# A change to a kernel

A Trainium2 kernel in Tile. Each change is traced through the code before it is run; then its result is given, and at the end why.

## The inputs

From the reference program:

~~~python
D_MODEL = 1024
BATCH = 1
SEQ = 256
DEPTH = 1
POOL_WINDOWS = (2, 4, 8, 16)
POOL_GROUPS = 4
POOL_GC = 64
POOL_W = POOL_GROUPS * POOL_GC
M_HEADS = 4
M_DH = 64
M_W = M_HEADS * M_DH
M_CONV = 4
M_CHUNK = 128
A_HEADS = 8
A_DH = 64
A_W = A_HEADS * A_DH
MOBA_BLOCK = 256
MOBA_TOPK = 3
Q_BLOCK = 128
MIX_W = POOL_W + M_W + A_W
OFF_MQK = POOL_W
OFF_MV = OFF_MQK + 2 * M_W
OFF_MO = OFF_MV + M_W
OFF_MI = OFF_MO + M_W
OFF_MF = OFF_MI + M_HEADS
OFF_A = OFF_MF + M_HEADS
IN_W = OFF_A + 3 * A_W
D_FF = 2816
FFN_CONV = 3
EPS = 1e-6
DEPTH_2 = 2
N_MIXERS = 3
REL_BUCKETS = 32
REL_EXACT = REL_BUCKETS // 2
REL_MAX_DIST = 128
ATTN_HEADS = 16
HEAD_DIM = D_MODEL // ATTN_HEADS
NSA_KV_HEADS = 4
NSA_QPG = ATTN_HEADS // NSA_KV_HEADS
CMP_STRIDE = 16
CMP_LEN = 2 * CMP_STRIDE
CMP_HIDDEN = 2 * HEAD_DIM
SEL_BLOCK = 64
SEL_COUNT = 16
NSA_WINDOW = 512
NSA_QBLOCK = 64
NSA_IN = ATTN_HEADS * HEAD_DIM + 6 * NSA_KV_HEADS * HEAD_DIM + 3 * ATTN_HEADS
HGRN_HEADS = 8
HGRN_CHUNK = 64
def setup_inputs(seed=0):
    out = dict(first_inputs(seed))
    for name, value in second_inputs(seed + 1).items():
        if name != "x":
            out[name + "_2"] = value
    return out
def setup_inputs(seed=0):
    import zlib
    import numpy as np
    out = dict(_drawn_inputs(seed))
    spreads = {}
    factors = {'ln1_g': 3.637,
     'm_b_i': 64.0,
     'm_norm_g': 8.0,
     'a_q_g': 8.0,
     'a_k_g': 8.0,
     'ln2_g': 4.077,
     'nsa_cmp_pos_2': 3.972,
     'hgrn_norm_gain_2': 25.229,
     'hgrn_lb_2': 3.053}
    for name, (base, spread) in spreads.items():
        noise = np.random.default_rng([zlib.crc32(name.encode()), seed]).standard_normal(out[name].shape)
        drawn = base * np.exp(spread * noise) if base else spread * noise
        out[name] = __import__('jax').numpy.asarray(drawn.astype(out[name].dtype))
    for name, factor in factors.items():
        out[name] = (out[name] * factor).astype(out[name].dtype)
    return out
~~~

## The kernel

This version passes the check below. Parts that the changes do not touch are left out, as marked.

~~~python
import math
import numpy as np
import concourse.bass as bass
import concourse.tile as tile
from concourse import mybir
F32 = mybir.dt.float32
F32R = mybir.dt.float32r
U32 = mybir.dt.uint32
AF = mybir.ActivationFunctionType
ALU = mybir.AluOpType
AX = mybir.AxisListType
PSUM = bass.MemoryType.PSUM
P = 128
S = 256
D = 1024
DFF = 2816
NEG = -1e30
ALPHA = 4.0 ** 0.25
PRI = 200
NH = 3
def _bucket(dist):
    n = np.maximum(dist, 0)
    nf = np.maximum(n, 1).astype(np.float64)
    large = 16 + np.floor(np.log(nf / 16.0) / math.log(8.0) * 16.0 + 1e-9).astype(np.int64)
    return np.where(n < 16, n, np.minimum(large, 31))
_CONST = {}
def _add(name, a):
    a = np.asarray(a, np.float32)
    full = np.zeros((P, int(np.prod(a.shape[1:]))), np.float32)
    full[: a.shape[0]] = a.reshape(a.shape[0], -1)
    _CONST[name] = full
def _make_constants():
    i = np.arange(P)
    _add("ident", np.eye(P))
    _add("mask1", np.concatenate([np.zeros((P, P)), np.where(i[None, :] <= i[:, None], 0.0, NEG)], axis=1))
    _add("cmaskT", np.where(i[:, None] <= i[None, :], 0.0, NEG))
# ... lines 37 to 58 left out
_COFF = {}
_CARR = []
# ... lines 61 to 65 left out
    _CARR.append(np.concatenate([_CONST[n] for n in _names], axis=1))
def kern(tc, A, out, upto=99, dbg=None):
    nc = tc.nc
    from contextlib import ExitStack
    ctx = ExitStack()
    with ctx:
        _kern(ctx, tc, nc, A, out, upto, dbg)
def _kern(ctx, tc, nc, A, out, upto, dbg):
    V, ACT, PE, POOL = nc.vector, nc.scalar, nc.tensor, nc.gpsimd
    cp = ctx.enter_context(tc.tile_pool(name="cp", bufs=1))
    wp = ctx.enter_context(tc.tile_pool(name="wp", bufs=4))
    xp = ctx.enter_context(tc.tile_pool(name="xp", bufs=2))
    pp = ctx.enter_context(tc.tile_pool(name="pp", bufs=4, space=PSUM))
    _n = [0]
    def nm(s):
        _n[0] += 1
        return f"{s}_{_n[0]}"
    def new_x(rms=False):
        t = xp.tile([P, D + 1], F32, tag="x", bufs=3, name=nm("x"))
        if rms:
            POOL.memset(t[:, D : D + 1], 32.0 * 1e-6 ** 0.5)
        return t
    x0 = []
    def load_x(tt):
        x0.append(new_x(True))
        nc.sync.dma_start(x0[tt][:, :D], A["x"][tt * P : (tt + 1) * P, :])
    load_x(0)
    cst = {0: cp.tile([P, P], F32, name="ident")}
    nc.sync.dma_start(cst[0], A["consts0"])
    def load_consts(i, pool, **kw):
        cst[i] = pool.tile([P, _CARR[i].shape[1]], F32, name=nm("cst"), **kw)
        nc.sync.dma_start(cst[i], A[f"consts{i}"])
    def C(name, rows=P):
        i, o, w = _COFF[name]
        return cst[i][:rows, o : o + w]
    units, held_units = [], set()
    def unit(kind, ap, shape):
        units.append((kind, ap, shape))
    def a_units(w, c0, n, kind="A"):
        for j in range(n):
            unit(kind, w[:, c0 + 256 * j : c0 + 256 * j + 256].rearrange("(k p) c -> p k c", p=P), [8, 256])
    def b_units(w, js):
        for j in js:
            unit("D", w[256 * j : 256 * j + 256, :].rearrange("(k p) c -> p k c", p=P), [2, 1024])
    def narrow(w, c0, n):
        unit("n", w[:, c0 : c0 + n].rearrange("(k p) c -> p k c", p=P), [8, n])
    def ffn_units(wg, cg, wu, cu, wd, nh=NH):
        for j in range(11):
            a_units(wg, cg + 256 * j, 1, "A" if j else "B")
            a_units(wu, cu + 256 * j, 1, "A" if j else "B")
            if j:
                if j > 11 - nh:
                    held_units.add(len(units))
                b_units(wd, [j - 1])
        held_units.add(len(units))
        b_units(wd, [10])
    pool_halves = set()
    def on_pool(a, step=1):
        pool_halves.update(range(2 * a, 2 * len(units), step))
    W = A["w_in"]
# ... lines 126 to 135 left out
    for li in range(2):
        ffn_units(A["ffn1_w_gate_2"][li], 0, A["ffn1_w_up_2"][li], 0, A["ffn1_w_down_2"][li])
        if li == 0:
            W = A["nsa_w_in_2"]
# ... lines 140 to 150 left out
        else:
            W = A["hgrn_w_in_2"]
# ... lines 153 to 159 left out
    PF, SP = 3, 5
    nxt = [0]
    hold = [None, 0]
    def load(i):
        if i >= len(units) or i in raws:
            return
        kind, ap, shape = units[i]
        t = wp.tile([P] + shape, F32, tag="raw", bufs=3, name=nm("raw"))
        if kind == "c":
            for lh in range(2):
                nc.sync.dma_start(t[64 * lh : 64 * lh + 64],
                                  A["nsa_cmp_w1_2"][ap, lh * 16 : lh * 16 + 16].rearrange("l d e -> d l e"))
        elif i < 2:
            for c in range(2):
                nc.sync.dma_start(t[:, 4 * c : 4 * c + 4], ap[:, 4 * c : 4 * c + 4])
        else:
            nc.sync.dma_start(t, ap)
        raws[i] = t
    def do_split(j):
# ... lines 179 to 183 left out
        raw = raws[i]
# ... lines 185 to 192 left out
        if kind == "n":
            w = wp.tile([P, h, 2, shape[1]], F32R, tag="hi", bufs=6, name=nm("hi"))
# ... lines 195 to 198 left out
        hi = pool.tile([P] + shape, F32R, tag="hi", bufs=b, name=nm("hi"))
        lo = pool.tile([P] + shape, F32R, tag=f"lo{c}", bufs=b // 2, name=nm("lo"))
# ... lines 201 to 203 left out
    def get():
        j = nxt[0]
        nxt[0] += 1
        for i in range(j // 2, j // 2 + PF + 1):
            load(i)
        for n in range(j, j + SP + 1):
            do_split(n)
        r = halves[j]
        halves[j] = None
        return r
    ident = C("ident")
    vecs = {}
    def load_vecs(parts):
        r0 = 0
        st = xp.tile([P, P], F32, tag="vst", bufs=1, name=nm("vst"))
# ... lines 219 to 223 left out
        ps = pp.tile([P, 512], F32, tag="acc1", bufs=2, name=nm("vps"))
        PE.transpose(ps[:, :P], st, ident)
        vt = cp.tile([P, n], F32, name=nm("vec"))
        V.tensor_copy(vt, ps[:, :n])
        r0 = 0
        for name, a in parts:
            vecs[name] = vt[:, r0 : r0 + a.shape[0]]
            r0 += a.shape[0]
    def all_vecs():
        load_vecs(
            [
                ("pool_scale", A["pool_scale"].rearrange("o (c p) -> (o c) p", p=P)),
                ("m_conv", A["m_conv"].rearrange("j (c p) -> (j c) p", p=P)),
                ("aqg", A["a_q_g2"]),
                ("akg", A["a_k_g2"]),
                ("lb", A["hgrn_lb_2"].rearrange("i (c p) -> (i c) p", p=P)),
            ]
        )
        for j in range(3):
            load_vecs([(f"ffn_conv{j}", A["ffn_conv"][j : j + 1].rearrange("o (c p) -> (o c) p", p=P))])
    def row_bc(ap, n, tag, bufs=1, pool=None):
        t = (pool or xp).tile([P, n], F32, tag=tag, bufs=bufs, name=nm("bc"))
        nc.sync.dma_start(t, ap.partition_broadcast(P))
        return t
    def psa():
        return pp.tile([P, 512], F32, tag="a", bufs=2, name=nm("psa"))
    def psb():
        return pp.tile([P, 512], F32, tag="b", bufs=2, name=nm("psb"))
    def psS(n="psS"):
        return pp.tile([P, 512], F32, tag="acc0", bufs=2, name=nm(n))
    def psT(n="psT"):
        return pp.tile([P, 512], F32, tag="acc1", bufs=2, name=nm(n))
    def v4(ps):
        return ps.rearrange("p (t s c) -> p t s c", t=2, s=2)
    def run(g):
        while True:
            try:
                next(g)
            except StopIteration as e:
                return e.value
    def drive(bulk, chains, n):
        for _ in bulk:
            for c in chains:
                for _ in range(n):
                    next(c, None)
    def end(*chains):
        chains = list(chains)
        while chains:
            chains = [c for c in chains if next(c, chains) is not chains]
    def gA(XT, alloc=None):
        r = []
        for c in range(2):
            hi, lo = get()
            ps = (alloc or psa)()
            r.append(ps)
            for k in range(8):
                PE.matmul(ps, hi[:, k, :], XT[:, k].rearrange("p t s c -> p (t s c)"), start=(k == 0), stop=False)
                PE.matmul(v4(ps)[:, :, 1, :], lo[:, k, :], XT[:, k, :, 0, :], start=False, stop=(k == 7))
            yield
        return r
    def mmA(XT, alloc=None):
        return run(gA(XT, alloc))
    def mmB_first(XT):
        ws, banks = [], [psa(), psa()]
        r = [[b[:, 256 * n : 256 * n + 256] for b in banks] for n in range(2)]
        for tt in range(2):
            for n in range(4):
                if tt == 0:
                    ws.append(get())
                hi, lo = ws[n]
                o = r[n // 2][tt]
                for k in range(4):
                    K = 4 * (n % 2) + k
                    PE.matmul(o, XT[:, K, tt, 0, :], hi[:, k, :], start=(K == 0), stop=False)
                    PE.matmul(o, XT[:, K, tt, 0, :], lo[:, k, :], start=False, stop=False)
                for k in range(4):
                    K = 4 * (n % 2) + k
                    PE.matmul(o, XT[:, K, tt, 1, :], hi[:, k, :], start=False, stop=(K == 7))
        return r
    def evA(pool, ps, scale=None, tag="z", bufs=None, out=None):
        z = out if out is not None else pool.tile([P, 2, 256], F32, tag=tag, name=nm("z"), **({} if bufs is None else {"bufs": bufs}))
        for c in range(2):
            s = pool.tile([P, 2, P], F32, tag="evs", bufs=2, name=nm("evs"))
            p4 = v4(ps[c])
            zc = z[:, c].rearrange("p (t c) -> p t c", t=2)
            if scale is None:
                ACT.activation(s, p4[:, :, 1, :], AF.Copy)
                V.tensor_tensor(zc, p4[:, :, 0, :], s, ALU.add)
            else:
                ACT.activation(s, p4[:, :, 1, :], AF.Copy, scale=scale)
                V.scalar_tensor_tensor(zc, p4[:, :, 0, :], scale, s, ALU.mult, ALU.add)
        return z
    def gB(XT):
        r = [psa(), psa()]
        for kh in range(2):
            hi, lo = get()
            n = hi.shape[2]
            for tt in range(2):
                for k in range(4):
                    K = 4 * kh + k
                    o = r[tt][:, :n]
                    PE.matmul(o, XT[:, K, tt, 0, :], hi[:, k, :], start=(K == 0), stop=False)
                    PE.matmul(o, XT[:, K, tt, 0, :], lo[:, k, :], start=False, stop=False)
                    PE.matmul(o, XT[:, K, tt, 1, :], hi[:, k, :], start=False, stop=(K == 7))
            yield
        return r
    def mmN(XT, n, pool, tag, bufs=1):
        pr = psa()
        for kh in range(2):
            w, _ = get()
            for k in range(4):
                K = 4 * kh + k
                PE.matmul(pr[: 2 * n], w[:, k].rearrange("p s c -> p (s c)"), XT[:, K].rearrange("p t s c -> p (t s c)"),
                          start=(K == 0), stop=(K == 7))
        r = pool.tile([2 * n, 2, 2, P], F32, tag=tag, bufs=bufs, name=nm("nr"))
        ACT.activation(r, v4(pr[: 2 * n]), AF.Copy)
        ps = psa()
        for tt in range(2):
            for s in range(2):
                PE.matmul(ps[:, n * tt : n * tt + n], r[:, tt, s, :], C(f"two{n}", 2 * n), start=(s == 0), stop=(s == 1))
        return ps[:, : 2 * n].rearrange("p (t c) -> p t c", t=2)
    def mmD(acc, H, k, w, tts, first, last, hfs=(0, 1)):
        hi, lo = w
        for tt in tts:
            for hf in hfs:
                cs = slice(hf * 512, (hf + 1) * 512)
                o = acc[tt][hf]
                PE.matmul(o, H[:, k, tt, 0, :], hi[:, 0, cs], start=first, stop=False)
                PE.matmul(o, H[:, k, tt, 0, :], lo[:, 0, cs], start=False, stop=False)
                PE.matmul(o, H[:, k, tt, 1, :], hi[:, 0, cs], start=False, stop=last)
    def new_acc(tt):
        return [(psS, psT)[tt]("acc") for _ in range(2)]
    def newXT():
        return xp.tile([P, 8, 2, 2, P], F32R, tag="XT", bufs=2, name=nm("XT"))
    def split_to(hi, lo, src):
        ACT.activation(hi, src, AF.Copy)
        V.tensor_tensor(lo, src, hi.bitcast(F32), ALU.subtract)
    def split_T(XT, k, z):
        split_to(XT[:, k, :, 0, :], XT[:, k, :, 1, :], z.rearrange("p (t c) -> p t c", t=2))
    def to_XT(XT, tt, x, k0=0, nk=8):
        for q in range(0, nk, 4):
            w = min(4, nk - q)
            ps = psb()
            for j in range(w):
                PE.transpose(ps[:, j * P : (j + 1) * P], x[:, (q + j) * P : (q + j + 1) * P], ident)
            ks = slice(k0 + q, k0 + q + w)
            split_to(XT[:, ks, tt, 0, :], XT[:, ks, tt, 1, :], ps[:, : w * P].rearrange("p (a b) -> p a b", a=w))
    mhalf = cp.tile([P, 16], F32, name="mhalf")
    V.memset(mhalf, -0.5)
    ACT.activation(cp.tile([P, 1], F32, name="warm"), mhalf[:, 0:1], AF.Square)
    def rsqrt(src, n, eps):
        r = xp.tile([P, 16], F32, tag="rsr", bufs=4, name=nm("rsr"))
        if eps:
            v = xp.tile([P, 16], F32, tag="rsv", bufs=4, name=nm("rsv"))
            POOL.tensor_scalar(v[:, :n], src, float(eps), None, ALU.add)
            src = v[:, :n]
        POOL.tensor_tensor(r[:, :n], src, mhalf[:, :n], ALU.pow)
        return r[:, :n]
    def rms_tile(tt, x, g, XT):
        ss = xp.tile([P, 1], F32, tag="ss", bufs=4, name=nm("ss"))
        y = xp.tile([P, D + 1], F32, tag="r", bufs=2, name=nm("r"))
        ACT.activation(y, x, AF.Square, scale=1.0 / 32, accum_out=ss)
        rs = rsqrt(ss, 1, 0)
        for hf in range(2):
            cs = slice(hf * 512, (hf + 1) * 512)
            V.scalar_tensor_tensor(y[:, cs], x[:, cs], rs, g[:, cs], ALU.mult, ALU.mult)
        to_XT(XT, tt, y[:, :D])
    def load_gb(g, b):
        t = xp.tile([P, 2, D], F32, tag="gb", bufs=1, name=nm("gb"))
        nc.sync.dma_start(t[:, 0, :], g.partition_broadcast(P))
        if b is not None:
            nc.sync.dma_start(t[:, 1, :], b.partition_broadcast(P))
        return t
    def ln_tile(tt, x, acc, gb, XT, final=False):
        y = new_x()
        r = xp.tile([P, D + 1], F32, tag="r", bufs=2, name=nm("r"))
        st = xp.tile([P, 4], F32, tag="st", bufs=4, name=nm("st"))
        for hf in range(2):
            cs = slice(hf * 512, (hf + 1) * 512)
            V.scalar_tensor_tensor(r[:, cs], x[:, cs], ALPHA, acc[hf], ALU.mult, ALU.add, accum_out=st[:, hf : hf + 1])
        V.tensor_scalar(st[:, 2:3], st[:, 0:1], st[:, 1:2], 1.0 / (32 * D), ALU.add, ALU.mult)
        V.tensor_scalar(r[:, D : D + 1], st[:, 2:3], 32.0, 32.0 * 1e-5 ** 0.5, ALU.mult, ALU.add)
        V.tensor_scalar(st[:, 3:4], st[:, 2:3], 32.0, None, ALU.mult)
        jk = xp.tile([P, D + 1], mybir.dt.bfloat16, tag="jk", bufs=1, name=nm("jk"))
        var = xp.tile([P, 1], F32, tag="ss", bufs=4, name=nm("var"))
        ACT.activation(jk, r, AF.Square, bias=st[:, 2:3], scale=-1.0 / 32, accum_out=var)
        rs = rsqrt(var, 1, 0)
        for hf in range(2):
            cs = slice(hf * 512, (hf + 1) * 512)
            V.scalar_tensor_tensor(y[:, cs], r[:, cs], st[:, 3:4], gb[:, 0, cs], ALU.subtract, ALU.mult)
        for hf in range(2):
            cs = slice(hf * 512, (hf + 1) * 512)
            V.scalar_tensor_tensor(y[:, cs], y[:, cs], rs, gb[:, 1, cs], ALU.mult, ALU.add)
        if final:
            nc.sync.dma_start(out[tt * P : (tt + 1) * P, :], y[:, :D])
        else:
            to_XT(XT, tt, y)
        return y
    def add_tile(tt, x, acc):
        y = new_x(True)
        for hf in range(2):
            cs = slice(hf * 512, (hf + 1) * 512)
            V.tensor_tensor(y[:, cs], acc[hf], x[:, cs], ALU.add)
        return y
    def ffn(XT, conv, half, finish):
        with tc.tile_pool(name=nm("ff"), bufs=2) as fp:
            nh = 2 if conv else NH
            hold[:] = fp, 2 * nh
            pend, held = None, []
            def conv_z(z, c0):
                y = fp.tile([P, 2, 256], F32, tag="cy", bufs=2, name=nm("cy"))
                for c in range(2):
                    w = [vecs[f"ffn_conv{j}"][:, c0 + c : c0 + c + 1] for j in range(3)]
                    V.tensor_scalar(y[:, c], z[:, c], w[2], None, ALU.mult)
                    V.scalar_tensor_tensor(y[:, c, 1:], z[:, c, :-1], w[1], y[:, c, 1:], ALU.mult, ALU.add)
                    V.scalar_tensor_tensor(y[:, c, 2:], z[:, c, :-2], w[0], y[:, c, 2:], ALU.mult, ALU.add)
                return y
            def z_of(pool, ps, c0):
                return conv_z(evA(pool, ps, tag="cz", bufs=2), c0) if conv else evA(pool, ps)
            def turn(src):
                pt = psa()
                for tt in range(2):
                    for c in range(2):
                        PE.transpose(pt[:, 256 * c + 128 * tt : 256 * c + 128 * tt + 128], src[:, tt, c * P : (c + 1) * P], ident)
                return pt.rearrange("p (c t) -> p c t", c=2)
            def times(h, a, b):
                if half:
                    V.scalar_tensor_tensor(h, a, 0.5, b, ALU.mult, ALU.mult)
                else:
                    V.tensor_tensor(h, a, b, ALU.mult)
            for j in range(11):
                sg = fp.tile([P, 2, 256], F32, tag="sg", name=nm("sg"))
# ... lines 456 to 458 left out
                if j == 0 and conv:
                    zs = []
                    for n, ps in enumerate((pg, pu)):
                        zt = fp.tile([P, 2, 256], F32, tag="cz", bufs=2, name=nm("zt"))
                        for tt in range(2):
                            ACT.activation(zt[:, tt], ps[tt][:, 0:256], AF.Copy)
                        zs.append(conv_z(turn(zt), 22 * n))
                    ACT.activation(sg, zs[0], AF.Silu)
                    times(h, sg, zs[1])
                elif j == 0:
# ... lines 469 to 471 left out
                    h = turn(sg)
                else:
                    zg = z_of(fp, mmA(XT), 2 * j)
                    ACT.activation(sg, zg, AF.Silu)
                    times(h, sg, z_of(fp, mmA(XT, psb), 22 + 2 * j))
                H = fp.tile([P, 2, 2, 2, P], F32R, tag="H", bufs=3, name=nm("H"))
                split_to(H[:, :, :, 0, :], H[:, :, :, 1, :], h.rearrange("p c (t x) -> p c t x", t=2))
                if j == 1:
                    acc = [new_acc(0), new_acc(1)]
                if j:
                    for c in range(2):
                        if j <= 11 - nh:
                            mmD(acc, pend, c, get(), (0, 1), j == 1 and c == 0, False)
                        else:
                            held.append((pend, c, get()))
                pend = H
            held += [(pend, c, get()) for c in range(2)]
            for tt in range(2):
                for hfs in ((0,), (1,)) if tt else ((0, 1),):
                    for n, (h, c, w) in enumerate(held):
                        mmD(acc, h, c, w, (tt,), False, n == len(held) - 1, hfs)
                finish(tt, acc[tt])
    def first_mix(XT, MT, W):
        with tc.tile_pool(name="m1", bufs=1) as mp:
            d = {}
            def sm(n="sm"):
                return mp.tile([P, 2, 4], F32, tag=nm("sm"), name=nm(n))
            def qk_m():
                pv, po = mmB_first(XT)
                d["va"] = va = mp.tile([P, 2, 4, 65], F32, name="va")
                POOL.memset(va, 1.0)
                d["so"] = so = mp.tile([P, 2, 256], F32, name="so")
# ... lines 504 to 510 left out
                for u in range(2):
                    z = evA(mp, (yield from gA(XT)), tag="t2", bufs=4)
                    y = mp.tile([P, 2, 256], F32, tag="t2", bufs=4, name=nm("my"))
# ... lines 514 to 518 left out
                    q = mp.tile([P, 2, 256], F32, tag=f"mT{u}", name=nm("mT"))
                    ACT.activation(q, y, AF.Silu)
                    if u == 1:
                        V.tensor_scalar(q, q, 0.125, None, ALU.mult)
                    mT.append(q)
                d["qT"], d["kT"] = mT
            def bulk_m():
                d["gt"] = gt = mp.tile([P, 2, 8], F32, name="gt")
                bif = row_bc(A["m_bif"], 8, "bif", pool=mp)
                V.tensor_tensor(gt, mmN(XT, 8, mp, "t2", 4), bif[:, None, :].broadcast_to([P, 2, 8]), ALU.add)
                yield
            def bulk_p():
                ps = yield from gA(XT)
                d["zp"] = zp = mp.tile([P, 2, 272], F32, tag="zp", name="zp")
                POOL.memset(zp[:, :, 0:16], 0.0)
                evA(mp, ps, out=zp[:, :, 16:272])
            def bulk_a(u):
                d["zq", u] = zq = evA(mp, (yield from gA(XT)), tag="zq", bufs=2)
                sq = mp.tile([P, 2, 256], F32, tag="t2", bufs=4, name=nm("asq"))
# ... lines 538 to 544 left out
                ss = mp.tile([P, 2, 8], F32, tag="ass", bufs=2, name=nm("ass"))
                V.tensor_copy(ss[:, 0, :], pq[:, 0:8])
                kn = mp.tile([P, 2, 4, 64], F32, tag="kn", bufs=1, name=nm("kn"))
                ks = mp.tile([P, 2, 4, 64], F32, tag="ks", bufs=1, name=nm("ks"))
# ... lines 549 to 555 left out
                d["rq", u] = rq = mp.tile([P, 8], F32, tag="rq", bufs=2, name=nm("rq"))
                V.tensor_scalar(rq, rs[:, 0:8], 0.125, None, ALU.mult)
                d["kn", u] = kn = mp.tile([P, 8, 64], F32, tag="kn", bufs=1, name=nm("kn"))
                V.tensor_tensor(kn, ks.rearrange("p t h d -> p (t h) d"), rs[:, 8:16, None].broadcast_to([P, 8, 64]), ALU.mult)
                d["vv", u] = vv = mp.tile([P, 2, 256], F32, tag="vv", bufs=2, name=nm("vv"))
                for tt in range(2):
                    ACT.activation(vv[:, tt], pv[tt][:, 0:256], AF.Copy)
            def mlstm():
# ... lines 564 to 586 left out
                er = mp.tile([4, 4, P], F32, tag="t2", bufs=4, name="er")
                V.tensor_copy(er, pr[0:4, :].rearrange("p (a b) -> p a b", a=4))
                yield
                mr = mp.tile([4, 2, P], F32, name="mr")
                rr = mp.tile([4, 4, P], F32, name="rr")
                for tt in range(2):
                    V.tensor_tensor_scan(mr[:, tt, :], er[:, tt, :], er[:, tt, :], -3e38, ALU.max, ALU.max)
                m1 = mp.tile([4, 1], F32, name="m1c")
# ... lines 595 to 603 left out
                rc = mp.tile([P, 4, 4], F32, name="rcol")
# ... lines 605 to 610 left out
                DT = mp.tile([P, 4, 2, P], F32, name="DT")
# ... lines 612 to 631 left out
                wk = mp.tile([P, 4], F32, name="wk")
# ... lines 633 to 638 left out
                kw = mp.tile([P, 4, 64], F32, name="kw")
# ... lines 640 to 646 left out
                cs_ = mp.tile([P, 2, 130], F32, name="cst1")
                V.tensor_copy(cs_, pcs[:, 0:260].rearrange("p (a b) -> p a b", a=2))
                yield
                aa = mp.tile([P, 4], F32, name="aa")
# ... lines 651 to 655 left out
                nd = mp.tile([P, 2, 4, 65], F32, name="nd")
# ... lines 657 to 675 left out
                dm = mp.tile([P, 8], F32, name="dm")
# ... lines 677 to 679 left out
                hc = mp.tile([P, 8, 64], F32, name="hc")
                V.tensor_tensor(hc, n8[:, :, 0:64], dm[:, :, None].broadcast_to([P, 8, 64]), ALU.mult)
                yield
                sq = mp.tile([P, 8, 64], F32, tag="t2", bufs=4, name="hsq")
                ACT.activation(sq, hc, AF.Square, scale=0.125)
                ss = mp.tile([P, 8], F32, tag="hss", bufs=2, name=nm("hss"))
# ... lines 686 to 693 left out
            def pooling():
                zp, rcc = d["zp"], C("rc").rearrange("p (a b) -> p a b", a=2)
                s2, s4 = [mp.tile([P, 2, 272], F32, tag="L", bufs=2, name=nm("sw")) for _ in range(2)]
                s8 = mp.tile([P, 272], F32, tag="LT", bufs=2, name="s8")
                dd = mp.tile([P, 2, 256], F32, tag="t2", bufs=4, name="dd")
# ... lines 699 to 710 left out
                po = mp.tile([P, 2, 256], F32, tag="t2", bufs=4, name="po")
# ... lines 712 to 717 left out
            def att(u):
                zq, kn, rq, vv = [d[n, u] for n in ("zq", "kn", "rq", "vv")]
                kT2 = mp.tile([P, 2, 256], F32, tag="kT2", bufs=2, name=nm("kT2"))
# ... lines 721 to 727 left out
                oo = mp.tile([P, 2, 4, 64], F32, tag="oo", bufs=1, name=nm("oo"))
                Ls, lls = [], []
                def scores(hp):
                    L = mp.tile([P, 2, 384], F32, tag="L", bufs=2, name=nm("L"))
                    mx = mp.tile([P, 2, 2], F32, tag="mx", bufs=2, name=nm("mx"))
                    ll = mp.tile([P, 2, 2], F32, tag="ll", bufs=2, name=nm("ll"))
                    Ls.append(L)
                    lls.append(ll)
                    for i in range(2):
# ... lines 737 to 745 left out
                        nb = mp.tile([P, 2], F32, tag="nb", bufs=2, name=nm("nb"))
# ... lines 747 to 753 left out
                def values(hp):
                    L, ll = Ls[hp], lls[hp]
                    V.reciprocal(ll, ll)
                    LT = mp.tile([P, 2, 384], F32, tag="LT", bufs=2, name=nm("LT"))
# ... lines 758 to 785 left out
            wpl = mp.tile([P, 2, P], F32, name="wpl")
# ... lines 787 to 791 left out
            gqk = mp.tile([P, 1], F32, name="gqk")
# ... lines 793 to 795 left out
            M = mlstm()
# ... lines 797 to 807 left out
    def nsa_mix(XT, MT, W):
        with tc.tile_pool(name="m2", bufs=1) as mp:
            d, biases = {}, {}
            load_consts(3, mp, tag="E", bufs=3)
            def load_bias(i):
                if i < 8:
                    b = mp.tile([P, 2, 384], F32, tag="bias", bufs=3, name=nm("bias"))
                    nc.sync.dma_start(b, toep[2 * i : 2 * i + 2].rearrange("h p j -> p h j"))
                    biases[i] = b
            for i in range(3):
                load_bias(i)
            pos = mp.tile([P, 2, 32], F32, name="posT")
            pst = mp.tile([64, 64], F32, tag="pcx", bufs=1, name="pst")
            nc.sync.dma_start(pst, A["nsa_cmp_pos_2"])
            w2 = mp.tile([P, 2, 2, 64], F32, tag="E", bufs=3, name="cw2")
# ... lines 823 to 825 left out
            def blocks():
# ... lines 827 to 835 left out
                for kv in range(2):
                    z = evA(mp, (yield from gA(XT)), tag="zq", bufs=2)
                    blk = mp.tile([P, 16, 2, 2, 15], F32, tag="QS", bufs=2, name=nm("blk"))
# ... lines 839 to 845 left out
            def hidden(kv):
                ph = psS()
                for l in range(16):
                    if l % 8 == 0:
                        w1, _ = get()
                    PE.matmul(ph[:, 0:60], w1[:, l % 8, :], d["blk"][kv][:, l].rearrange("p c r n -> p (c r n)"),
                              start=(l == 0), stop=(l == 15))
                d["hid", kv] = hid = mp.tile([P, 4, 16], F32, tag=f"hid{kv}", name=nm("hid"))
                V.memset(hid, 0.0)
                ACT.activation(hid[:, :, 0:15], ph[:, 0:60].rearrange("p (g n) -> p g n", g=4), AF.Gelu_apprx_tanh)
            kc = mp.tile([P, 4, 2, 16], F32, name="kc")
            vblk = mp.tile([P, 4, 4, 64], F32, name="vblk")
            def compressed():
# ... lines 859 to 866 left out
                hrep = mp.tile([P, 4, 4, 32], F32, tag="T", bufs=2, name="hrep")
# ... lines 868 to 879 left out
            KH = mp.tile([P, 4, 2, 256], F32R, name="KH")
            KL = mp.tile([P, 4, 2, 256], F32R, name="KL")
            def keys(br):
                z = evA(mp, (yield from gA(XT)), tag="zq", bufs=2)
                for r in range(2):
                    rs = slice(64 * r, 64 * r + 64)
                    for o in (r, 1 - r):
                        ACT.activation(KH[64 * o : 64 * o + 64, r::2, br, :], z[rs], AF.Copy)
                        V.tensor_tensor(KL[64 * o : 64 * o + 64, r::2, br, :], z[rs], KH[rs, r::2, br, :].bitcast(F32), ALU.subtract)
            vv = [mp.tile([P, 2, 256], F32, name=f"v{br}") for br in range(2)]
            gate = mp.tile([P, 2, 16, 3], F32, name="gate")
            gc = mp.tile([P, 2, 16], F32, name="gc")
            def gates():
                ACT.activation(gate, mmN(XT, 48, mp, "wo").rearrange("p t (h b) -> p t h b", b=3), AF.Sigmoid)
                V.tensor_scalar(gc[:, 1, :], gate[:, 0, :, 0], C("cvalid"), None, ALU.mult)
                V.tensor_copy(gc[:, 0, :], gate[:, 1, :, 0])
                yield
            def bulk_q(u):
                d["zq", u] = evA(mp, (yield from gA(XT)), scale=0.125, tag="zq", bufs=2)
            def group(u):
                zq = d["zq", u]
                QS = mp.tile([P, 2, 2, 256], F32R, tag="QS", bufs=2, name=nm("QS"))
# ... lines 902 to 906 left out
                oo = mp.tile([P, 2, 4, 64], F32, tag="oo", bufs=1, name=nm("oo"))
                Es, lls, pos_ = {}, {}, {}
                def logits():
# ... lines 910 to 915 left out
                    d["lc"] = lc = mp.tile([P, 8, 15], F32, tag="lc", bufs=1, name=nm("lc"))
                    d["mc"] = mc = mp.tile([P, 8], F32, tag="mc", bufs=2, name=nm("mc"))
# ... lines 918 to 926 left out
                def weights():
# ... lines 928 to 932 left out
                    pcx = mp.tile([P, 2, 4, 32], F32, tag="pcx", bufs=1, name=nm("pcx"))
# ... lines 934 to 939 left out
                    d["pcT"] = pcT = mp.tile([P, 2, P], F32, tag="pcT", bufs=1, name=nm("pcT"))
                    ACT.activation(pcT, pt[:, 0:256].rearrange("p (a b) -> p a b", a=2), AF.Copy)
                def first():
                    pc = psb().rearrange("p (t c) -> p t c", t=2)
                    for tt in range(2):
                        PE.matmul(pc[:, tt, 0:256], d["pcT"][:, tt, :], vblk[:, u].rearrange("p a b -> p (a b)"), start=True, stop=True)
                    ACT.activation(oo, pc.rearrange("p t (h d) -> p t h d", d=64), AF.Copy)
                def scores(j):
                    if j % 2 == 0:
                        lls[j // 2] = mp.tile([P, 2, 2, 2], F32, tag="ll", bufs=4, name=nm("ll"))
# ... lines 950 to 955 left out
                    E = mp.tile([P, 768], F32, tag="E", bufs=3, name=nm("E"))
                    E0 = E[:, 0:256].rearrange("p (b s) -> p b s", b=2)
                    E1 = E[:, 256:768].rearrange("p (b s) -> p b s", b=2)
                    mx = mp.tile([P, 4], F32, tag="mx", bufs=4, name=nm("mx"))
# ... lines 960 to 974 left out
                def turned(j):
# ... lines 976 to 983 left out
                    T = mp.tile([P, 6, P], F32, tag="T", bufs=2, name=nm("T"))
# ... lines 985 to 987 left out
                def values(j):
# ... lines 989 to 999 left out
                    if j % 2 == 1:
# ... lines 1001 to 1003 left out
                        w = mp.tile([P, 2, 2, 2, 64], F32, tag="wo", bufs=1, name=nm("wo"))
# ... lines 1005 to 1042 left out
    def hgrn_mix(XT, MT, W):
        with tc.tile_pool(name="m3", bufs=1) as mp:
            load_consts(4, mp)
            lbv = vecs["lb"].rearrange("p (i h) -> p i h", i=2)
            lm = mp.tile([P, 8], F32, name="lm")
            e = mp.tile([P, 2, 8], F32, name="lbe")
# ... lines 1049 to 1054 left out
            lb = mp.tile([P, 8], F32, name="lb")
            V.tensor_tensor(lb, e[:, 0], e[:, 1], ALU.add)
            V.tensor_tensor(lb, lb, e[:, 0], ALU.subtract)
            om = mp.tile([P, 8], F32, name="om")
# ... lines 1059 to 1061 left out
            for n in range(2):
                t = mp.tile([P, 2, 2, P], F32, name=f"AT{n}")
# ... lines 1064 to 1067 left out
            def gv(pg, pv):
                gz = mp.tile([P, 2, 2, P], F32, tag="gz", bufs=2, name=nm("gz"))
                vv = mp.tile([P, 2, 256], F32, tag="vv", bufs=2, name=nm("vv"))
                for tt in range(2):
                    g = pg[tt][:, 0:256].rearrange("p (c d) -> p c d", c=2)
                    ACT.activation(gz[:, tt], g, AF.Sigmoid)
                    V.tensor_tensor(gz[:, tt], gz[:, tt], g, ALU.mult)
                    ACT.activation(vv[:, tt], pv[tt][:, 0:256], AF.Copy)
                g3 = gz.rearrange("p t c d -> p (t c) d")
                POOL.tensor_tensor(g3, g3, hg[:, None, :].broadcast_to([P, 4, P]), ALU.mult)
                return gz, vv
            def bulk(u):
# ... lines 1080 to 1083 left out
                ff = mp.tile([P, 2, 256], F32, tag="ff", bufs=2, name=nm("ff"))
                kk = mp.tile([P, 2, 256], F32, tag="kk", bufs=2, name=nm("kk"))
# ... lines 1086 to 1092 left out
                qq = mp.tile([P, 2, 256], F32, tag="qq", bufs=2, name=nm("qq"))
# ... lines 1094 to 1099 left out
            def heads(u):
                ff, kk, qq, gz, vv = d[u]
                AT = ATs[u % 2]
# ... lines 1103 to 1107 left out
                qe = mp.tile([P, 2, 256], F32, tag="qe", bufs=2, name=nm("qe"))
# ... lines 1109 to 1113 left out
                for n, m in enumerate((1, 2, 4, 8, 16, 32, 64)):
# ... lines 1115 to 1126 left out
                    nt = mp.tile([P, 2, 2 * nb], F32, tag=f"tot{m}", bufs=1, name=nm("tot"))
# ... lines 1128 to 1137 left out
                A1 = mp.tile([P, 2, P], F32, tag="A1", bufs=2, name=nm("A1"))
# ... lines 1139 to 1146 left out
                ss = mp.tile([P, 4], F32, tag="oss", bufs=2, name=nm("oss"))
                jk = mp.tile([P, P], F32, tag="jk", bufs=1, name=nm("jk"))
# ... lines 1149 to 1153 left out
                oo = mp.tile([P, 2, 256], F32, tag="oo", bufs=2, name=nm("oo"))
                for tt in range(2):
                    for c in range(2):
                        V.scalar_tensor_tensor(oo[:, tt, c * P : (c + 1) * P], po[:, tt, c * P : (c + 1) * P],
                                               rs[:, 2 * tt + c : 2 * tt + c + 1], gz[:, tt, c, :], ALU.mult, ALU.mult)
                    to_XT(MT, tt, oo[:, tt], 2 * u, 2)
                    yield
            run(bulk(0))
            prev = []
            for u in range(4):
                g = heads(u)
                if u < 3:
                    drive(bulk(u + 1), prev + [g], 2)
                    end(*prev, g)
                else:
                    drive(W.early(), [g], 1)
                    end(g)
    class Out:
        def __init__(self, MT):
            self.MT = MT
        def early(self):
            self.acc = [[psa(), psa()], None]
            ws = []
            for n in range(6):
                ws.append(get())
                mmD(self.acc, self.MT, n, ws[n], (0,), n == 0, False)
                yield
            self.acc[1] = [psS("acc"), psS("acc")]
            for n in range(6):
                mmD(self.acc, self.MT, n, ws[n], (1,), n == 0, False)
                yield
        def last(self, finish):
            ws = [get(), get()]
            for tt in range(2):
                for hf in range(2):
                    for n in range(2):
                        mmD(self.acc, self.MT, 6 + n, ws[n], (tt,), False, n == 1, (hf,))
                finish(tt, self.acc[tt])
    g1 = load_gb(A["ln1_g"], None)
# ... lines 1193 to 1195 left out
    XT = newXT()
    for tt in range(2):
# ... lines 1198 to 1203 left out
    def load_bias_consts(mp):
        cst[1] = mp.tile([P, 768], F32, tag="LT", bufs=2, name="cst1")
        POOL.dma_start(cst[1][0:33, 0:512], A["consts1"][0:33])
        rb = mp.tile([33, 16], F32, name="rb")
        V.memset(rb, 1.0)
        POOL.dma_start(rb[0:32], A["rel_bias_2"])
        return rb
    def relative_bias(mp, rb):
        prv = psT()
        PE.matmul(prv[0:16], rb, C("oh", 33), start=True, stop=True)
        rv = mp.tile([P, 768], F32, tag="L", bufs=2, name="rv")
        V.tensor_copy(rv[0:16, 0:512], prv[0:16])
        POOL.dma_start(scr, rv[0:16, 0:512])
    def bias_tiles():
        sa = scr[:, :]
        i = POOL.dma_start(toep, bass.AP(tensor=sa.tensor, offset=sa.offset + 127, ap=[[512, 16], [-1, P], [1, 384]]))
        tc.keep_in_program_order(i)
    x = list(x0)
    def done(n):
        if upto == n:
            for tt in range(2):
                nc.sync.dma_start(out[tt * P : (tt + 1) * P, :], x[tt][:, :D])
        return upto == n
    MT = newXT()
    W = Out(MT)
    first_mix(XT, MT, W)
    if dbg is not None and upto == 0:
        t = xp.tile([P, 8, 512], F32, name="dbgt")
# ... lines 1232 to 1234 left out
    XT = newXT()
    XTn = [XT]
    def fin_a(tt, acc):
        with tc.high_priority(offset=PRI):
            x[tt] = add_tile(tt, x[tt], acc)
            rms_tile(tt, x[tt], g2[:, 0, :], XTn[0])
    W.last(fin_a)
    if done(1):
        return
    bias_tiles()
    XTn = [newXT()]
    def fin_b(tt, acc):
        with tc.high_priority(offset=PRI):
            x[tt] = add_tile(tt, x[tt], acc)
            to_XT(XTn[0], tt, x[tt])
    ffn(XT, True, False, fin_b)
    if done(2):
        return
    n = 3
    for li in range(2):
        gb = load_gb(A["ln_gain_2"][li, 0:1], A["ln_bias_2"][li, 0:1])
        XT, XTn = XTn[0], [newXT()]
        def fin(tt, acc):
            with tc.high_priority(offset=PRI):
                x[tt] = ln_tile(tt, x[tt], acc, gb, XTn[0])
        ffn(XT, False, True, fin)
        if done(n):
            return
        n += 1
        gb = load_gb(A["ln_gain_2"][li, 1:2], A["ln_bias_2"][li, 1:2])
        XT, MT = XTn[0], newXT()
        W = Out(MT)
        (nsa_mix if li == 0 else hgrn_mix)(XT, MT, W)
        XTn = [newXT()]
        W.last(fin)
        if done(n):
            return
        n += 1
        gb = load_gb(A["ln_gain_2"][li, 2:3], A["ln_bias_2"][li, 2:3])
        XT, XTn = XTn[0], [newXT() if li == 0 else None]
        if li == 1:
            def fin(tt, acc):
                with tc.high_priority(offset=PRI):
                    ln_tile(tt, x[tt], acc, gb, None, final=True)
        ffn(XT, False, True, fin)
        if done(n):
            return
        n += 1
_OUT = ((256, 1024), "float32")
# ... lines 1284 to 1303 left out
def kernel(**inputs):
    import concourse.bacc as _bacc
    from concourse.bass_utils import run_bass_kernel_spmd as _run
    nc = _bacc.Bacc("TRN2", target_bir_lowering=False, num_devices=1)
    arrays, args = {}, {}
    for name, a in _layout(inputs).items():
        arrays[f"in_{name}_dram"] = a
        args[name] = nc.dram_tensor(f"in_{name}_dram", a.shape, mybir.dt.from_np(a.dtype), kind="ExternalInput").ap()
    out = nc.dram_tensor("out_0_dram", _OUT[0], mybir.dt.from_np(np.dtype(_OUT[1])), kind="ExternalOutput").ap()
# ... lines 1313 to 1317 left out
~~~

## The check

Each version is built for the chip and then run in the instruction-level simulator with its race detector on. The run must end, and the outputs must be finite and agree with the reference within bounds. A version can fail by a data race, a semaphore race, a deadlock, NaN or inf, wrong values, a read of memory that it has not written, or a refusal by the build. The simulator fills memory that was never written with NaN and refuses most reads of bytes that still belong to an earlier tile. Tile gives a tile its slot at its first write; tiles of one tag take their slots in the order in which the code first writes them, while other ready work may be reordered; a deadlock over slots is found when the kernel is built.

## Change 1, to the kernel above

~~~diff
--- before.py
+++ after.py
@@ -18,6 +18,7 @@
 ALPHA = 4.0 ** 0.25
 PRI = 200
 NH = 3
+LNNS = (4900, 4500)
 def _bucket(dist):
     n = np.maximum(dist, 0)
     nf = np.maximum(n, 1).astype(np.float64)
@@ -253,6 +254,18 @@
         return pp.tile([P, 512], F32, tag="acc0", bufs=2, name=nm(n))
     def psT(n="psT"):
         return pp.tile([P, 512], F32, tag="acc1", bufs=2, name=nm(n))
+    later = []
+    def behind(ns, ins):
+        later.append([ns, ins])
+    def bulk_mm(o, l, r, start, stop, ns=107):
+        i = PE.matmul(o, l, r, start=start, stop=stop)
+        for e in list(later):
+            e[0] -= ns
+            if e[0] <= 0:
+                later.remove(e)
+                for t in e[1]:
+                    tc.add_manual_dep(t.ins, i.ins.name,
+                                      mybir.DependencyInfo(mybir.DependencyClass.NoSync, mybir.DependencyReason.DATA))
     def v4(ps):
         return ps.rearrange("p (t s c) -> p t s c", t=2, s=2)
     def run(g):
@@ -277,8 +290,8 @@
             ps = (alloc or psa)()
             r.append(ps)
             for k in range(8):
-                PE.matmul(ps, hi[:, k, :], XT[:, k].rearrange("p t s c -> p (t s c)"), start=(k == 0), stop=False)
-                PE.matmul(v4(ps)[:, :, 1, :], lo[:, k, :], XT[:, k, :, 0, :], start=False, stop=(k == 7))
+                bulk_mm(ps, hi[:, k, :], XT[:, k].rearrange("p t s c -> p (t s c)"), k == 0, False, 213)
+                bulk_mm(v4(ps)[:, :, 1, :], lo[:, k, :], XT[:, k, :, 0, :], False, k == 7)
             yield
         return r
     def mmA(XT, alloc=None):
@@ -294,11 +307,11 @@
                 o = r[n // 2][tt]
                 for k in range(4):
                     K = 4 * (n % 2) + k
-                    PE.matmul(o, XT[:, K, tt, 0, :], hi[:, k, :], start=(K == 0), stop=False)
-                    PE.matmul(o, XT[:, K, tt, 0, :], lo[:, k, :], start=False, stop=False)
+                    bulk_mm(o, XT[:, K, tt, 0, :], hi[:, k, :], K == 0, False)
+                    bulk_mm(o, XT[:, K, tt, 0, :], lo[:, k, :], False, False)
                 for k in range(4):
                     K = 4 * (n % 2) + k
-                    PE.matmul(o, XT[:, K, tt, 1, :], hi[:, k, :], start=False, stop=(K == 7))
+                    bulk_mm(o, XT[:, K, tt, 1, :], hi[:, k, :], False, K == 7)
         return r
     def evA(pool, ps, scale=None, tag="z", bufs=None, out=None):
         z = out if out is not None else pool.tile([P, 2, 256], F32, tag=tag, name=nm("z"), **({} if bufs is None else {"bufs": bufs}))
@@ -322,9 +335,9 @@
                 for k in range(4):
                     K = 4 * kh + k
                     o = r[tt][:, :n]
-                    PE.matmul(o, XT[:, K, tt, 0, :], hi[:, k, :], start=(K == 0), stop=False)
-                    PE.matmul(o, XT[:, K, tt, 0, :], lo[:, k, :], start=False, stop=False)
-                    PE.matmul(o, XT[:, K, tt, 1, :], hi[:, k, :], start=False, stop=(K == 7))
+                    bulk_mm(o, XT[:, K, tt, 0, :], hi[:, k, :], K == 0, False)
+                    bulk_mm(o, XT[:, K, tt, 0, :], lo[:, k, :], False, False)
+                    bulk_mm(o, XT[:, K, tt, 1, :], hi[:, k, :], False, K == 7)
             yield
         return r
     def mmN(XT, n, pool, tag, bufs=1):
@@ -348,9 +361,9 @@
             for hf in hfs:
                 cs = slice(hf * 512, (hf + 1) * 512)
                 o = acc[tt][hf]
-                PE.matmul(o, H[:, k, tt, 0, :], hi[:, 0, cs], start=first, stop=False)
-                PE.matmul(o, H[:, k, tt, 0, :], lo[:, 0, cs], start=False, stop=False)
-                PE.matmul(o, H[:, k, tt, 1, :], hi[:, 0, cs], start=False, stop=last)
+                bulk_mm(o, H[:, k, tt, 0, :], hi[:, 0, cs], first, False, 213)
+                bulk_mm(o, H[:, k, tt, 0, :], lo[:, 0, cs], False, False, 213)
+                bulk_mm(o, H[:, k, tt, 1, :], hi[:, 0, cs], False, last, 213)
     def new_acc(tt):
         return [(psS, psT)[tt]("acc") for _ in range(2)]
     def newXT():
@@ -360,12 +373,13 @@
         V.tensor_tensor(lo, src, hi.bitcast(F32), ALU.subtract)
     def split_T(XT, k, z):
         split_to(XT[:, k, :, 0, :], XT[:, k, :, 1, :], z.rearrange("p (t c) -> p t c", t=2))
-    def to_XT(XT, tt, x, k0=0, nk=8):
+    def to_XT(XT, tt, x, k0=0, nk=8, ns=0):
         for q in range(0, nk, 4):
             w = min(4, nk - q)
             ps = psb()
-            for j in range(w):
-                PE.transpose(ps[:, j * P : (j + 1) * P], x[:, (q + j) * P : (q + j + 1) * P], ident)
+            ts = [PE.transpose(ps[:, j * P : (j + 1) * P], x[:, (q + j) * P : (q + j + 1) * P], ident) for j in range(w)]
+            if ns:
+                behind(ns + 150 * q, ts)
             ks = slice(k0 + q, k0 + q + w)
             split_to(XT[:, ks, tt, 0, :], XT[:, ks, tt, 1, :], ps[:, : w * P].rearrange("p (a b) -> p a b", a=w))
     mhalf = cp.tile([P, 16], F32, name="mhalf")
@@ -394,7 +408,7 @@
         if b is not None:
             nc.sync.dma_start(t[:, 1, :], b.partition_broadcast(P))
         return t
-    def ln_tile(tt, x, acc, gb, XT, final=False):
+    def ln_tile(tt, x, acc, gb, XT, final=False, ns=0):
         y = new_x()
         r = xp.tile([P, D + 1], F32, tag="r", bufs=2, name=nm("r"))
         st = xp.tile([P, 4], F32, tag="st", bufs=4, name=nm("st"))
@@ -417,7 +431,7 @@
         if final:
             nc.sync.dma_start(out[tt * P : (tt + 1) * P, :], y[:, :D])
         else:
-            to_XT(XT, tt, y)
+            to_XT(XT, tt, y, ns=ns)
         return y
     def add_tile(tt, x, acc):
         y = new_x(True)
@@ -490,7 +504,7 @@
                 for hfs in ((0,), (1,)) if tt else ((0, 1),):
                     for n, (h, c, w) in enumerate(held):
                         mmD(acc, h, c, w, (tt,), False, n == len(held) - 1, hfs)
-                finish(tt, acc[tt])
+                finish(tt, acc[tt], LNNS[tt])
     def first_mix(XT, MT, W):
         with tc.tile_pool(name="m1", bufs=1) as mp:
             d = {}
@@ -1188,7 +1202,7 @@
                 for hf in range(2):
                     for n in range(2):
                         mmD(self.acc, self.MT, 6 + n, ws[n], (tt,), False, n == 1, (hf,))
-                finish(tt, self.acc[tt])
+                finish(tt, self.acc[tt], LNNS[1] if tt else 0)
     g1 = load_gb(A["ln1_g"], None)
     load(0)
     load_x(1)
@@ -1234,7 +1248,7 @@
     g2 = load_gb(A["ln2_g"], None)
     XT = newXT()
     XTn = [XT]
-    def fin_a(tt, acc):
+    def fin_a(tt, acc, ns):
         with tc.high_priority(offset=PRI):
             x[tt] = add_tile(tt, x[tt], acc)
             rms_tile(tt, x[tt], g2[:, 0, :], XTn[0])
@@ -1243,7 +1257,7 @@
         return
     bias_tiles()
     XTn = [newXT()]
-    def fin_b(tt, acc):
+    def fin_b(tt, acc, ns):
         with tc.high_priority(offset=PRI):
             x[tt] = add_tile(tt, x[tt], acc)
             to_XT(XTn[0], tt, x[tt])
@@ -1254,9 +1268,9 @@
     for li in range(2):
         gb = load_gb(A["ln_gain_2"][li, 0:1], A["ln_bias_2"][li, 0:1])
         XT, XTn = XTn[0], [newXT()]
-        def fin(tt, acc):
+        def fin(tt, acc, ns):
             with tc.high_priority(offset=PRI):
-                x[tt] = ln_tile(tt, x[tt], acc, gb, XTn[0])
+                x[tt] = ln_tile(tt, x[tt], acc, gb, XTn[0], ns=ns)
         ffn(XT, False, True, fin)
         if done(n):
             return
@@ -1273,7 +1287,7 @@
         gb = load_gb(A["ln_gain_2"][li, 2:3], A["ln_bias_2"][li, 2:3])
         XT, XTn = XTn[0], [newXT() if li == 0 else None]
         if li == 1:
-            def fin(tt, acc):
+            def fin(tt, acc, ns):
                 with tc.high_priority(offset=PRI):
                     ln_tile(tt, x[tt], acc, gb, None, final=True)
         ffn(XT, False, True, fin)
~~~

### Trace

1. Hunks in order.
- `LNNS = (4900, 4500)`: a module constant.
- `later`, `behind`, `bulk_mm`: a list of pending transposes, and a matmul wrapper that counts `ns` down and then calls `tc.add_manual_dep`.
- `gA`, `mmB_first`, `gB`, `mmD`: each `PE.matmul` becomes `bulk_mm`, touching the same PSUM banks (tags a, b, acc0, acc1).
- `to_XT`: collects its transposes in `ts` and registers them when `ns` is nonzero; tag b and XT as before.
- `ln_tile`: passes `ns` on.
- `ffn` and `Out.last`: call `finish` with a third argument.
- `fin_a`, `fin_b` and both `fin`: accept `ns`.
No tile, tag, shape or semaphore is added.

2. Are the matmuls the same? In `gA` the first call passes `k == 0, False, 213` as start, stop, ns; the old form was `start=(k == 0), stop=False`. The second passes `False, k == 7`. `mmB_first` passes `K == 0, False`, then `False, False`, then `False, K == 7`. `gB` matches the same way, and `mmD` passes `first, False`, `False, False`, `False, last`. Every flag equals its old one, so the accumulation groups are unchanged.

3. Do all calls match their signatures? `finish(tt, acc[tt], LNNS[tt])` and `finish(tt, self.acc[tt], LNNS[1] if tt else 0)` reach `fin_a`, `fin_b`, `fin` and the final `fin`, all of which now take three arguments. The call in `heads`, `to_XT(MT, tt, oo[:, tt], 2 * u, 2)`, keeps `ns=0`. `rms_tile` calls `to_XT` without ns. `later` is defined in `_kern` before any use and is only mutated, so no rebinding is needed. The loop walks `list(later)`, so removal is safe.

4. What does an edge do? The transpose `t.ins` is the first argument and the later matmul's name the second. The evident meaning is that the transpose is scheduled after the matmul, although it was traced before it. Both are TensorE instructions. The Trainium skill's TensorE page states that MATMULs start and complete in program order, and a transpose there is a MATMUL with transpose mode on, so a NoSync edge within that queue gives a real order. Data waits from transpose to `split_to` still come from tracking. The danger is a cycle: a matmul that needs XT data made by the very transposes placed behind it. If the direction were the opposite, the edge would agree with trace order and could not form one.

5. First case: `ffn` with `fin`, tt = 0. The two `to_XT` groups register 4900 and 4900 + 150*4 = 5500. Which bulk matmuls follow? With `nh = 3`, `j <= 8` goes straight to `mmD`, j = 9 and 10 put 4 entries in `held`, and the tail adds 2, so there are 6. For tt = 1 the code runs two hf passes of 6 entries and 3 matmuls: 36 matmuls at 213.
- 23*213 = 4899 leaves 1, so the 24th fires the first group.
- 26*213 = 5538, so the 26th fires the second.
Both fall inside the 36. Those matmuls read `H`, `hi`, `lo` held earlier and write `acc[1]` (tag acc1), while the transposes write tag b from `y` of tt = 0. Nothing in the 36 reads the new XT. No cycle here, and `later` is empty before the tt = 1 registration.

6. Second case: tt = 1, registering 4500 and 5100, from `ffn` or `Out.last`. The next bulk matmuls read the new XT. If the next stage opens with `mmB_first`, its loop is tt outer: for tt = 0, n = 0..3, each n issues 8 + 4 = 12 matmuls, 48 in all at 107.
- 42*107 = 4494 leaves 6; the 43rd (n = 3) fires the first group.
- 47*107 = 5029; 48*107 = 5136, so the 48th, the last of tt = 0, fires the second.
All read `XT[:, K, 0, ...]`, written by the tt = 0 transposes, never by the tt = 1 ones. So it holds.

7. Does each following stage open that way? If it opened with `gA`, whose operand is `XT[:, k]` over both t, a cycle would follow. In `ffn`, lines 456 to 458 are left out, yet the j == 0 branch uses `ps[tt][:, 0:256]` from `(pg, pu)`, which is the [n][tt] form that `mmB_first` returns, and `ffn_units` marks j = 0 with kind "B". In `nsa_mix`, the start of `blocks` is left out; the `vv` pair of [P, 2, 256] tiles has that same result shape. In `hgrn_mix`, the start of `bulk` is left out; `gv(pg, pv)` indexes `pg[tt][:, 0:256]`, which either `mmB_first` or `gB` results would suit. These are unseen lines and stay undecided; the printed shapes give no stage that begins with `gA`.

8. Could the 48 matmuls depend on tt = 1 transposes through slots? `mmB_first` takes `psa()` twice, tag a. After `ffn` the accumulators sit in acc0 and acc1. After `Out.last`, `acc[0]` is in tag a and is released once `ln_tile(0)` has read it, with no tt = 1 transpose involved. The transposes take tag b, and no tag-b tile is written by `mmB_first`. Weights: the four `get()` calls need four hi slots. Held weights of the previous `ffn` were last read by the 36 matmuls, and those of `Out.last` before its `finish(1)`. Splits ahead of the fourth may wait for slots, but the 48 matmuls do not need them.

9. Does XT tracking see tt = 0 reads and tt = 1 writes as disjoint? The writes `XT[:, ks, tt, 0, :]` interleave with tt = 0 blocks in the free dimension but share no byte. Tracking by enclosing range rather than by pattern would create a false dependency and hence a cycle. No printed line decides this. The exact byte sets are disjoint, and the tt-outer loop of `mmB_first` is only useful under exact tracking.

10. Other slots: MT from `newXT()` needs the older XT slot, freed by the previous stage's matmuls. Tag x (3 slots) frees old `x[0]` after `ln_tile(0)` has read it. Tag r (2 slots) has no reader after y is formed. None waits on a delayed transpose in a ring.

11. Leftovers: the final `fin` registers nothing, since its `ln_tile` has `final=True`. The conv `ffn` uses `fin_b`, which drops ns, so its shorter held list (`nh = 2`: 4 entries, 24 matmuls, 5112) never meets 5500. Out of `Out.last`, tt = 0 gives 0 and registers nothing, which suits its short tt = 1 tail of 4 * 3 = 12 matmuls.

12. Is the builder call acceptable? `add_manual_dep` is given an instruction, a name and a `DependencyInfo`, but no `reason`. Whether the reason may be omitted is not visible in the code; the remaining arguments have the expected form.

13. Weighing: values and memory accesses are unchanged; only the order on TensorE moves. The riskiest new edge is the 5100 one, closed by `for tt in range(2):` outermost in `mmB_first`, which puts 48 matmuls (5136) on tt = 0. The residual risk is a build-time cycle, should a hidden stage opening or the tracker's granularity differ, with a refused call behind it. The forecast is a pass.

Verdict before the run: it passes the check (chance of passing: 80 in 100).

### Result

The version passed the check.

## Why change 1 passed

A near version deadlocked:

~~~text
DeadlockException: Deadlock detected!
Tile hi_1290_6669 (needed by I-6671, InstActivation from kernel.py::202) is waiting for a slot of tag 'hi' of pool 'wp' (bufs=6); all of that tag's slots are held by hi_1244_6440, hi_1250_6463, hi_1253_6485, hi_1261_6547, hi_1263_6551, hi_1288_6653.
Tile raw_1310_6832 (needed by I-6833, InstDMACopy from kernel.py::177) is waiting for a slot of tag 'raw' of pool 'wp' (bufs=3); all of that tag's slots are held by raw_1287_6651, raw_1292_6685, raw_1300_6780.
Tile gb_1594_8300 (needed by I-8301, InstDMACopy from kernel.py::407) is waiting for a slot of tag 'gb' of pool 'xp' (bufs=1); all of that tag's slots are held by gb_1281_6641.
[cut]
~~~

From that version to this one (the hunks that bear on the fault; 6 others are left out):

~~~diff
--- before.py
+++ after.py
@@ -432,5 +432,5 @@
             nc.sync.dma_start(out[tt * P : (tt + 1) * P, :], y[:, :D])
         else:
-            to_XT(XT, tt, y, ns=LNNS[tt])
+            to_XT(XT, tt, y, ns=ns)
         return y
     def add_tile(tt, x, acc):
@@ -1203,5 +1203,5 @@
                     for n in range(2):
                         mmD(self.acc, self.MT, 6 + n, ws[n], (tt,), False, n == 1, (hf,))
-                finish(tt, self.acc[tt])
+                finish(tt, self.acc[tt], LNNS[1] if tt else 0)
     g1 = load_gb(A["ln1_g"], None)
     load(0)
~~~

The weakest place is a transpose placed behind a matmul that needs its own result. The rule comes from the code: `tc.add_manual_dep` puts the transposes behind the matmul that uses up `ns`, so enough bulk matmuls independent of them must follow.

`Out.last` has only 12 after `finish(0)`: 12 × 213 = 2556. `LNNS[1] if tt else 0` therefore delays nothing for tt = 0.

The near version had `to_XT(XT, tt, y, ns=LNNS[tt])`, giving 4900 and 5500. Left over are 2344 and 2944, which at 107 are used up by matmuls 22 and 28 of `mmB_first`, if the next stage opens with it. Matmul 22 reads K = 5, made by the second group; that group waits for matmul 28, which reads K = 1, made by the first group; that one waits for matmul 22. This is a cycle.

The message names only full slots, not this pair. Weights whose matmuls cannot run keep `hi` and `raw`, and `gb_1281_6641` is held; that this is the stage after a `W.last(fin)` is likely. The deadlock was found at build, so nothing reached a chip.

In the passing version tt = 1 waits for 5100, within 48 × 107 = 5136.

The trace in hindsight. The forecast was right. Step 6 decided it for tt = 1 (43rd and 48th of 48 matmuls) and step 5 for `ffn` tt = 0 (24th and 26th of 36). Step 11 touched the near fault, counting "4 * 3 = 12 matmuls", but did not follow a nonzero delay into the cycle.

Step 7 rested on left-out lines: the openings of `blocks` and `bulk`, and in `ffn` the lines that make `pg, pu`. Step 9 left the tracker's granularity open, and step 12 the missing `reason`. The pass settles that the build accepts the call and that none of these makes a cycle here; it does not show how the hidden openings are written.

To carry over. When a manual dependency pushes an instruction behind a later one chosen by a running cost, count at every call site how many matmuls independent of its result follow, and check that the cost is used up among them.
